# A change to a kernel

A Trainium2 kernel in Tile. Each change is traced through the code before it is run; then its result is given, and at the end why.

## The inputs

From the reference program:

~~~python
D_MODEL = 1024
BATCH = 1
SEQ = 1024
DEPTH = 1
HG_HEADS = 8
HG_EXPAND = 128
HG_KEY_DIM = HG_HEADS * HG_EXPAND
HG_VAL_DIM = D_MODEL
HG_HEAD_V = HG_VAL_DIM // HG_HEADS
HG_CHUNK = 64
ATT_Q_HEADS = 16
ATT_KV_HEADS = 4
ATT_HEAD_DIM = 64
ATT_GROUP = ATT_Q_HEADS // ATT_KV_HEADS
ATT_WIDTH = ATT_Q_HEADS * ATT_HEAD_DIM
KV_WIDTH = ATT_KV_HEADS * ATT_HEAD_DIM
WINDOW = 128
ATT_BLOCK = WINDOW
EPS = 1e-6
IN_SIZES = [
    HG_KEY_DIM,
    HG_KEY_DIM,
    HG_VAL_DIM,
    HG_VAL_DIM,
    ATT_WIDTH,
    KV_WIDTH,
    KV_WIDTH,
    ATT_WIDTH,
    D_MODEL,
    D_MODEL,
]
D_IN = sum(IN_SIZES)
SPLIT_POINTS = [int(s) for s in np.cumsum(IN_SIZES)[:-1]]
kernel_name = "hybrid_hgrn2_swa_sink_gated_block"
_drawn_inputs = setup_inputs
def setup_inputs(seed: int = 0) -> dict:
    key = jax.random.key(seed)
    ks = jax.random.split(key, 12)
    f32 = jnp.float32
    return {
        "x": jax.random.normal(ks[0], (BATCH, SEQ, D_MODEL), f32),
        "norm_w": 1.0 + 0.02 * jax.random.normal(ks[1], (DEPTH, D_MODEL), f32),
        "w_in": jax.random.normal(ks[2], (DEPTH, D_MODEL, D_IN), f32) * D_MODEL ** -0.5,
        "hgrn_lower_bound": 0.1 * jax.random.normal(ks[3], (DEPTH + 1, HG_KEY_DIM), f32),
        "hgrn_norm_w": 1.0 + 0.02 * jax.random.normal(ks[4], (DEPTH, HG_VAL_DIM), f32),
        "w_branch_hgrn": jax.random.normal(ks[5], (DEPTH, HG_VAL_DIM, D_MODEL), f32) * HG_VAL_DIM ** -0.5,
        "attn_sinks": 0.5 * jax.random.normal(ks[6], (DEPTH, ATT_Q_HEADS), f32),
        "w_branch_attn": jax.random.normal(ks[7], (DEPTH, ATT_WIDTH, D_MODEL), f32) * ATT_WIDTH ** -0.5,
        "w_out": jax.random.normal(ks[8], (DEPTH, D_MODEL, D_MODEL), f32) * D_MODEL ** -0.5,
        "final_norm_w": 1.0 + 0.02 * jax.random.normal(ks[9], (D_MODEL,), f32),
    }
def setup_inputs(seed=0):
    import zlib
    import numpy as np
    out = dict(_drawn_inputs(seed))
    spreads = {}
    factors = {'norm_w': 5.613,
     'hgrn_lower_bound': 8.0,
     'hgrn_norm_w': 28.027,
     'attn_sinks': 64.0,
     'final_norm_w': 8.117}
    for name, (base, spread) in spreads.items():
        noise = np.random.default_rng([zlib.crc32(name.encode()), seed]).standard_normal(out[name].shape)
        drawn = base * np.exp(spread * noise) if base else spread * noise
        out[name] = __import__('jax').numpy.asarray(drawn.astype(out[name].dtype))
    for name, factor in factors.items():
        out[name] = (out[name] * factor).astype(out[name].dtype)
    return out
~~~

## The kernel

This version passes the check below.

~~~python
from contextlib import ExitStack
import numpy as np
import concourse.bacc as _bacc
import concourse.bass as bass
import concourse.bass_isa as bass_isa
import concourse.tile as _tile
from concourse import mybir
from concourse._compat import with_exitstack
from concourse.bass_utils import run_bass_kernel_spmd as _run
from concourse.masks import make_identity
F32 = mybir.dt.float32
F16 = mybir.dt.float16
I32 = mybir.dt.int32
U8 = mybir.dt.uint8
AF = mybir.ActivationFunctionType
ALU = mybir.AluOpType
AX = mybir.AxisListType
PSUM = bass.MemoryType.PSUM
P = 128
T = 1024
D = 1024
KT = D // P
NB = T // P
HALF = 512
EPS = 1e-6
NEG = -3.0e38
HQ, HF, HV, HG = 0, 1024, 2048, 3072
AQ, AK, AV, AG = 4096, 5120, 5376, 5632
MH, MA = 6656, 7680
NH = 8
DH = 64
ZS = 2.0**-19
def phys(n):
    return n // 2 if n % 2 == 0 else 4 + n // 2
ROWS = np.concatenate(
    [np.arange(2 * p * P, (2 * p + 1) * P) for p in range(4)]
    + [np.arange((2 * p + 2) * P - 1, (2 * p + 1) * P - 1, -1) for p in range(4)]
)
def view(ap, off, dims):
    base = ap[:, off : off + 1]
    return bass.AP(tensor=base.tensor, offset=base.offset, ap=[base.ap[0]] + dims)
@with_exitstack
def hybrid_block(ctx: ExitStack, tc: _tile.TileContext, x, norm_w, w_in, hlb, hnw, wbh, sinks, wba, w_out, fnw, out):
    nc = tc.nc
    V, A, G, PE, SP = nc.vector, nc.scalar, nc.gpsimd, nc.tensor, nc.sync
    const = ctx.enter_context(tc.tile_pool(name="const", bufs=1))
    wp = ctx.enter_context(tc.tile_pool(name="wp", bufs=3))
    sl = ctx.enter_context(tc.tile_pool(name="sl", bufs=23))
    tiny = ctx.enter_context(tc.tile_pool(name="tiny", bufs=4))
    pj = ctx.enter_context(tc.tile_pool(name="pj", bufs=3, space=PSUM))
    sm = ctx.enter_context(tc.tile_pool(name="sm", bufs=5, space=PSUM))
    uid = [0]
    def nm(s):
        uid[0] += 1
        return f"{s}{uid[0]}"
    def slot(name, shape=None, dt=F32):
        return sl.tile(shape or [P, 1024], dt, tag="s4", name=nm(name))
    def small(name, w, dt=F32, bufs=4):
        return tiny.tile([P, w], dt, tag=f"{name}_{w}", name=nm(name), bufs=bufs)
    def bank(name, pool=None):
        pool = pool or sm
        return pool.tile([P, HALF], F32, tag="bk", name=nm(name))
    def rsqrt(out_ap, in_ap, w):
        h = small("rq_h", w)
        y = small("rq_y", w)
        t = small("rq_t", w)
        yi = small("rq_i", w, I32)
        V.tensor_scalar(yi[:], in_ap.bitcast(I32), 1, None, ALU.logical_shift_right)
        V.tensor_scalar(y[:].bitcast(I32), yi[:], -1.0, float(0x5F3759DF), ALU.mult, ALU.add)
        V.tensor_scalar(h[:], in_ap, -0.5, None, ALU.mult)
        for it in range(3):
            V.tensor_tensor(t[:], y[:], y[:], ALU.mult)
            V.tensor_tensor(t[:], t[:], h[:], ALU.mult)
            dst = out_ap if it == 2 else y[:]
            V.scalar_tensor_tensor(dst, t[:], 1.5, y[:], ALU.add, ALU.mult)
    def pow2_scale(mx, bits):
        r = small("p2_r", 1)
        u = small("p2_u", 1, I32)
        inv = small("p2_inv", 1, bufs=8)
        s = small("p2_s", 1, bufs=8)
        G.partition_all_reduce(r[:], mx, channels=P, reduce_op=bass_isa.ReduceOp.max)
        V.tensor_scalar(r[:], r[:], 1e-30, None, ALU.max)
        V.tensor_scalar(u[:], r[:].bitcast(I32), 0x7F800000, None, ALU.bitwise_and)
        V.tensor_scalar(inv[:], u[:].bitcast(F32), 2.0 ** (1 - bits), None, ALU.mult)
        V.reciprocal(s[:], inv[:])
        return s, inv
    ident = const.tile([P, P], F32, name="ident")
    make_identity(nc, ident[:])
    ones = const.tile([P, 1], F16, name="ones")
    G.memset(ones[:], 1.0)
    nw = const.tile([P, KT], F32, name="nw")
    SP.dma_start(nw[:], norm_w[0].rearrange("(k p) -> p k", p=P))
    xh = const.tile([P, KT, T], F16, name="xh")
    xl = const.tile([P, KT, T], F16, name="xl")
    class Block:
        def __init__(self, src, cols, act_inv):
            self.src, self.cols, self.act_inv = src, cols, act_inv
        def load(self):
            self.raw = wp.tile([P, KT, 256], F32, tag="raw", name=nm("raw"), bufs=2)
            SP.dma_start(self.raw[:], self.src[:, self.cols : self.cols + 256].rearrange("(k p) c -> p k c", p=P))
        def convert(self):
            mx = small("wmx", 1)
            V.tensor_reduce(mx[:], self.raw[:], axis=AX.XY, op=ALU.max, apply_absolute_value=True)
            s, inv = pow2_scale(mx[:], 14)
            self.hi = wp.tile([P, KT, 256], F16, tag="wh", name=nm("wh"), bufs=4)
            self.lo = wp.tile([P, KT, 256], F16, tag="wl", name=nm("wl"), bufs=4)
            A.activation(self.hi[:], self.raw[:], AF.Copy, scale=s[:])
            V.scalar_tensor_tensor(self.lo[:], self.raw[:], s[:], self.hi[:], ALU.mult, ALU.subtract)
            self.wscale_inv = inv
            self.c = None
        def outscale(self):
            if self.c is None:
                self.c = small("wc", 1, bufs=12)
                V.tensor_tensor(self.c[:], self.wscale_inv[:], self.act_inv()[:], ALU.mult)
            return self.c
    class Background:
        def __init__(self):
            self.gens, self.rate, self.acc, self.turn = [], 0.5, 0.0, 0
        def add(self, g):
            self.gens.append(g)
        def step(self, ns):
            self.acc = self.acc + ns * self.rate if self.gens else 0.0
            while self.acc > 0 and self.gens:
                self.acc -= self.one()
        def one(self):
            i = self.turn % len(self.gens)
            try:
                cost = next(self.gens[i])
                self.turn = i + 1
                return cost
            except StopIteration:
                self.gens.pop(i)
                self.turn = i
                return 0.0
        def drain(self):
            while self.gens:
                self.one()
    bg = Background()
    PASSES = ((0, 0), (0, 1), (1, 0))
    def mm_T(ps, blk, ci, act, t0):
        n = 0
        for wi, ai in PASSES:
            w = (blk.hi, blk.lo)[wi]
            for k in range(KT):
                PE.matmul(
                    ps, w[:, k, ci * P : (ci + 1) * P], act(ai, k, t0, HALF), start=(n == 0), stop=(n == 3 * KT - 1)
                )
                n += 1
            bg.step(1710)
    def mm_tok(ps, blk, act, t0, n0=0, ncol=256):
        n = 0
        for wi, ai in PASSES:
            w = (blk.hi, blk.lo)[wi]
            for k in range(KT):
                PE.matmul(
                    ps, act(ai, k, t0, P), w[:, k, n0 : n0 + ncol], start=(n == 0), stop=(n == 3 * KT - 1)
                )
                n += 1
    def xact(ai, k, t0, n):
        return (xh, xl)[ai][:, k, t0 : t0 + n]
    todo = []
    def unit_block(blk, body):
        todo.append((blk, body))
    xinv = []
    def xinv_get():
        return xinv[0]
    nmx = small("nmx", 1)
    V.tensor_reduce(nmx[:], nw[:], axis=AX.X, op=ALU.max, apply_absolute_value=True)
    sx, sxi = pow2_scale(nmx[:], 10)
    sxi_c = const.tile([P, 1], F32, name="sxi_c")
    V.tensor_copy(sxi_c[:], sxi[:])
    xinv.append(sxi_c)
    nws = const.tile([P, KT], F32, name="nws")
    V.tensor_scalar(nws[:], nw[:], sx[:], None, ALU.mult)
    blocks = []
    heads = [dict() for _ in range(NH)]
    ohT, oaT = [None] * NH, [None] * NH
    tmp_tiles = {}
    def half_tmp(name, dt=F32, bufs=3):
        return tiny.tile([P, HALF], dt, tag=name, name=nm(name), bufs=bufs)
    lbc = const.tile([P, NH], F32, name="lbc")
    oml = const.tile([P, NH], F32, name="oml")
    hn = const.tile([P, NH], F32, name="hn")
    snk = const.tile([P, 16], F32, name="snk")
    amask = const.tile([P, 2, 256], F32, name="amask")
    lmask = {}
    sc_bufs = []
    def setup_small():
        l0 = small("l0", NH)
        l1 = small("l1", NH)
        m = small("lm", NH)
        SP.dma_start(l0[:], hlb[0].rearrange("(h p) -> p h", p=P))
        SP.dma_start(l1[:], hlb[1].rearrange("(h p) -> p h", p=P))
        SP.dma_start(hn[:], hnw[0].rearrange("(h p) -> p h", p=P))
        SP.dma_start(snk[:], sinks.broadcast_to([P, 16]))
        V.tensor_tensor(m[:], l0[:], l1[:], ALU.max)
        V.tensor_tensor(l0[:], l0[:], m[:], ALU.subtract)
        V.tensor_tensor(l1[:], l1[:], m[:], ALU.subtract)
        A.activation(l0[:], l0[:], AF.Exp)
        A.activation(l1[:], l1[:], AF.Exp)
        V.tensor_tensor(m[:], l0[:], l1[:], ALU.add)
        V.reciprocal(m[:], m[:])
        V.tensor_tensor(lbc[:], l0[:], m[:], ALU.mult)
        V.tensor_scalar(oml[:], lbc[:], -1.0, 1.0, ALU.mult, ALU.add)
        for c in (1, 2, 4, 8, 16, 32, 64):
            f = small("mk", P)
            G.memset(f[:], 1.0)
            J = 64 // c
            fv = f[:].rearrange("p (j e i) -> p j e i", j=J, e=2)
            G.affine_select(fv, fv, [[-2 * c, J], [-c, 2], [0, c]], ALU.is_ge, 0.0, base=0, channel_multiplier=1)
            G.affine_select(fv, fv, [[2 * c, J], [c, 2], [0, c]], ALU.is_ge, 0.0, base=c - 1, channel_multiplier=-1)
            mk = const.tile([P, HALF], U8, name=f"lmask{c}")
            V.tensor_copy(
                mk[:].rearrange("p (m t) -> p m t", m=4),
                f[:].rearrange("p (o t) -> p o t", o=1).broadcast_to([P, 4, P]),
            )
            lmask[c] = mk
        G.memset(amask[:], 0.0)
        m0, m1 = amask[:, 0], amask[:, 1]
        G.affine_select(m0[:, 0:P], m0[:, 0:P], [[-1, P]], ALU.is_ge, NEG, base=0, channel_multiplier=1)
        G.affine_select(m0[:, P:256], m0[:, P:256], [[-1, P]], ALU.is_ge, NEG, base=P - 2, channel_multiplier=-1)
        G.affine_select(m1[:, 0:P], m1[:, 0:P], [[1, P]], ALU.is_ge, NEG, base=-P, channel_multiplier=1)
        G.affine_select(m1[:, P:256], m1[:, P:256], [[1, P]], ALU.is_ge, NEG, base=0, channel_multiplier=-1)
        for i in range(2):
            s = slot("sc")
            G.memset(s[:], 0.0)
            sc_bufs.append(s)
    def load_x(i):
        xt = slot("xt")
        SP.dma_start(xt[:], x[0, i * P : (i + 1) * P, :])
        return xt
    def norm_x(xt):
        junk = slot("xj")
        ss = small("xss", 1)
        A.activation(junk[:], xt[:], AF.Square, accum_out=ss[:])
        V.tensor_scalar(ss[:], ss[:], 1.0 / D, EPS, ALU.mult, ALU.add)
        r = small("xr", 1)
        rsqrt(r[:], ss[:], 1)
        V.tensor_scalar(xt[:], xt[:], r[:], None, ALU.mult)
    def transpose_x(tiles, half):
        for k in range(KT):
            ps = bank("xT")
            for j in range(4):
                PE.transpose(ps[:, j * P : (j + 1) * P], tiles[j][:, k * P : (k + 1) * P], ident[:])
            dst = slice(half * HALF, (half + 1) * HALF)
            A.activation(xh[:, k, dst], ps[:], AF.Copy, scale=nws[:, k : k + 1])
            V.scalar_tensor_tensor(xl[:, k, dst], ps[:], nws[:, k : k + 1], xh[:, k, dst], ALU.mult, ALU.subtract)
    def u_hf(h0):
        def body(blk):
            c = blk.outscale()
            for i in range(2):
                h = h0 + i
                f, k = slot("f"), slot("k")
                heads[h].update(f=f, k=k)
            for half in range(2):
                for i in range(2):
                    h = h0 + i
                    sli = slice(half * HALF, (half + 1) * HALF)
                    ps = bank("pf", pj)
                    mm_T(ps[:], blk, i, xact, half * HALF)
                    sg = half_tmp("sg", bufs=5)
                    A.activation(sg[:], ps[:], AF.Sigmoid, scale=c[:])
                    f, k = heads[h]["f"], heads[h]["k"]
                    V.tensor_scalar(f[:, sli], sg[:], oml[:, h : h + 1], lbc[:, h : h + 1], ALU.mult, ALU.add)
                    V.tensor_scalar(k[:, sli], f[:, sli], -1.0, 1.0, ALU.mult, ALU.add)
        return body
    def silu_from(ps, c, dst):
        sg = half_tmp("sg", bufs=5)
        A.activation(sg[:], ps[:], AF.Sigmoid, scale=c[:])
        V.scalar_tensor_tensor(dst, ps[:], c[:], sg[:], ALU.mult, ALU.mult)
    def u_hq(h0):
        def body(blk):
            c = blk.outscale()
            for i in range(2):
                heads[h0 + i]["q"] = slot("q")
            for half in range(2):
                for i in range(2):
                    ps = bank("pq", pj)
                    mm_T(ps[:], blk, i, xact, half * HALF)
                    sg = half_tmp("sg", bufs=5)
                    A.activation(sg[:], ps[:], AF.Sigmoid, scale=c[:])
                    q = heads[h0 + i]["q"][:, half * HALF : (half + 1) * HALF]
                    V.scalar_tensor_tensor(q, ps[:], ZS, sg[:], ALU.mult, ALU.mult)
            kap = const.tile([P, 2], F32, name=f"kap{h0}")
            V.tensor_scalar(kap[:, 0:1], c[:], 1.0 / ZS, None, ALU.mult)
            V.tensor_scalar(kap[:, 1:2], kap[:, 0:1], kap[:, 0:1], 1.0 / P, ALU.mult, ALU.mult)
            heads[h0]["kap"] = heads[h0 + 1]["kap"] = kap
        return body
    def tok_units(blk, dsts):
        c = blk.outscale()
        for tp in range(NB // 2):
            ps = bank("pv", pj)
            psv = ps[:].rearrange("p (t n) -> p t n", t=2)
            for i in range(2):
                mm_tok(psv[:, i], blk, xact, (2 * tp + i) * P)
                bg.step(2780)
            for j in range(2):
                A.activation(dsts[j][:, 2 * tp : 2 * tp + 2, :], psv[:, :, j * P : (j + 1) * P], AF.Copy, scale=c[:])
    def u_hv(h0):
        def body(blk):
            for i in range(2):
                heads[h0 + i]["v"] = slot("v", [P, NB, P])
            tok_units(blk, [heads[h0]["v"], heads[h0 + 1]["v"]])
            for i in range(2):
                bg.add(hgrn(h0 + i))
        return body
    def hgrn(h):
        hd = heads[h]
        q, k, f, v, kap = hd["q"], hd["k"], hd["f"], hd["v"], hd["kap"]
        sc = sc_bufs[h % 2]
        qk = slot("qk")
        G.tensor_tensor(qk[:], q[:], k[:], ALU.mult)
        G.tensor_tensor(q[:], q[:], f[:], ALU.mult)
        qkp = slot("qkp", [P, 2, T], F16)
        A.activation(qkp[:, 0], qk[:], AF.Copy)
        V.tensor_tensor(qkp[:, 1], qk[:], qkp[:, 0], ALU.subtract)
        yield 0
        ptot = slot("pt")
        prod, off = f, 0
        for c in (1, 2, 4, 8, 16, 32, 64):
            n = 256 // c
            km = tiny.tile([P, HALF], F32, tag="km", name=nm("km"), bufs=2)
            kdims = [[HALF + c, 2], [2 * c, n], [1, c]]
            qdims = [[HALF - c, 2], [2 * c, n], [1, c]]
            A.activation(view(km, 0, [[c, 2], [2 * c, n], [1, c]]), view(k, 0, kdims), AF.Copy)
            yield 0
            lv = bank("lv")
            for m in range(4):
                PE.matmul(
                    lv[:, m * P : (m + 1) * P].rearrange("p (j e i) -> p j e i", e=2, i=c),
                    km[:, m * P : (m + 1) * P],
                    view(q, m * P + c, [[2 * c, 64 // c], [HALF - c, 2], [1, c]]),
                    start=True,
                    stop=True,
                )
            pdims = [[c, 2], [2 * c, n], [1, c]]
            V.copy_predicated(view(sc, c, qdims), view(lmask[c], 0, pdims), view(lv, 0, pdims))
            po = off if c > 1 else 0
            nb = HALF // c
            G.tensor_tensor(
                view(q, c, qdims), view(q, c, qdims), view(prod, po, [[nb + 1, 2], [2, n], [0, c]]), ALU.mult
            )
            V.tensor_tensor(
                view(k, 0, kdims), view(k, 0, kdims), view(prod, po + 1, [[nb - 1, 2], [2, n], [0, c]]), ALU.mult
            )
            noff = off + 2 * nb if c > 1 else 0
            G.tensor_tensor(
                ptot[:, noff : noff + nb], view(prod, po, [[2, nb]]), view(prod, po + 1, [[2, nb]]), ALU.mult
            )
            prod, off = ptot, noff
            yield 880
        dp = bank("dp")
        for c in range(NB):
            for e in range(2):
                PE.matmul(dp[:, c : c + 1], qkp[:, e, c * P : (c + 1) * P], ones[:], start=(e == 0), stop=(e == 1))
        diag = small("diag", NB)
        V.tensor_copy(diag[:], dp[:, 0:NB])
        kt = slot("kt", [P, NB, P])
        for b in range(2):
            ps = bank("ktp")
            for j in range(4):
                PE.transpose(ps[:, j * P : (j + 1) * P], k[:, (4 * b + j) * P : (4 * b + j + 1) * P], ident[:])
            A.activation(kt[:, 4 * b : 4 * b + 4, :], ps[:].rearrange("p (j d) -> p j d", j=4), AF.Copy)
            yield 450 + 220
        st = slot("st", [P, NB, P])
        ub = [bank("up"), bank("up")]
        def u_of(n):
            b, j = divmod(phys(n), 4)
            return ub[b][:, j * P : (j + 1) * P]
        for b in range(2):
            for j in range(4 - b):
                PE.matmul(ub[b][:, j * P : (j + 1) * P], kt[:, 4 * b + j], v[:, 4 * b + j], start=True, stop=True)
            yield 880
        V.tensor_copy(st[:, 1], u_of(0))
        for n in range(1, NB - 1):
            pn = prod[:, off + phys(n) : off + phys(n) + 1]
            V.scalar_tensor_tensor(st[:, n + 1], st[:, n], pn, u_of(n), ALU.mult, ALU.add)
        yield 0
        o = slot("o", [P, NB, P])
        ss = small("oss", NB)
        for b in range(2):
            ps = bank("op")
            for j in range(4):
                p = 4 * b + j
                n = 2 * j + b
                po_ = ps[:, j * P : (j + 1) * P]
                PE.matmul(po_, sc[:, p * P : (p + 1) * P], v[:, p], start=True, stop=(n == 0))
                if n > 0:
                    PE.matmul(po_, q[:, p * P : (p + 1) * P], st[:, n], start=False, stop=True)
                if j == 1:
                    yield 880
            for j in range(4):
                p = 4 * b + j
                V.scalar_tensor_tensor(
                    o[:, p], v[:, p], diag[:, p : p + 1], ps[:, j * P : (j + 1) * P], ALU.mult, ALU.add
                )
                junk = tiny.tile([P, P], F32, tag="junk", name=nm("junk"), bufs=2)
                A.activation(junk[:], o[:, p], AF.Square, accum_out=ss[:, p : p + 1])
            yield 880
        V.tensor_scalar(ss[:], ss[:], kap[:, 1:2], EPS, ALU.mult, ALU.add)
        rs = small("ors", NB)
        rsqrt(rs[:], ss[:], NB)
        V.tensor_scalar(rs[:], rs[:], kap[:, 0:1], None, ALU.mult)
        G.tensor_tensor(o[:], o[:], rs[:].rearrange("p (c o) -> p c o", o=1).broadcast_to([P, NB, P]), ALU.mult)
        yield 300
        yield 300
        ohT[h] = slot("ohT")
        for b in range(2):
            ps = bank("oT")
            for j in range(4):
                PE.transpose(ps[:, j * P : (j + 1) * P], o[:, 4 * b + j], ident[:])
            A.activation(ohT[h][:, b * HALF : (b + 1) * HALF], ps[:], AF.Copy, scale=hn[:, h : h + 1])
            yield 450
    kk = [None] * 4
    va = [None, None]
    ainv = {}
    def u_ak(blk):
        c = blk.outscale()
        ainv["k"] = const.tile([P, 1], F32, name="akc")
        V.tensor_scalar(ainv["k"][:], c[:], 0.125 / ZS / ZS, None, ALU.mult)
        for g in range(4):
            kk[g] = slot("kk", [P, 2, T], F16)
        for half in range(2):
            sli = slice(half * HALF, (half + 1) * HALF)
            for j in range(2):
                ps = bank("pk", pj)
                mm_T(ps[:], blk, j, xact, half * HALF)
                for e in range(2):
                    g = 2 * j + e
                    rows = slice(e * DH, (e + 1) * DH)
                    for d in range(2):
                        A.activation(kk[g][d * DH : (d + 1) * DH, 0, sli], ps[rows], AF.Copy, scale=ZS)
                    for d in range(2):
                        V.scalar_tensor_tensor(
                            kk[g][d * DH : (d + 1) * DH, 1, sli], ps[rows], ZS, kk[g][rows, 0, sli], ALU.mult,
                            ALU.subtract,
                        )
    def u_av(blk):
        c = blk.outscale()
        ainv["v"] = const.tile([P, 1], F32, name="avc")
        V.tensor_scalar(ainv["v"][:], c[:], 2.0**-14 / ZS, None, ALU.mult)
        for e in range(2):
            va[e] = slot("va", [P, NB, 256], F16)
        for tp in range(NB // 2):
            ps = bank("pv", pj)
            psv = ps[:].rearrange("p (t n) -> p t n", t=2)
            for i in range(2):
                mm_tok(psv[:, i], blk, xact, (2 * tp + i) * P)
                bg.step(2780)
            A.activation(va[0][:, 2 * tp : 2 * tp + 2, :], psv, AF.Copy, scale=ZS)
            V.scalar_tensor_tensor(
                va[1][:, 2 * tp : 2 * tp + 2, :], psv, ZS, va[0][:, 2 * tp : 2 * tp + 2, :], ALU.mult, ALU.subtract
            )
    def u_aq(r):
        def body(blk):
            c = blk.outscale()
            qsc = const.tile([P, 1], F32, name=f"qsc{r}")
            V.tensor_tensor(qsc[:], c[:], ainv["k"][:], ALU.mult)
            qs = [slot("qs", [P, 2, T], F16) for _ in range(2)]
            for half in range(2):
                sli = slice(half * HALF, (half + 1) * HALF)
                for a in range(2):
                    ps = bank("paq", pj)
                    mm_T(ps[:], blk, a, xact, half * HALF)
                    for e in range(2):
                        rows, other = slice(e * DH, (e + 1) * DH), slice((1 - e) * DH, (2 - e) * DH)
                        A.activation(qs[a][rows, e, sli], ps[rows], AF.Copy, scale=ZS)
                        V.scalar_tensor_tensor(
                            qs[a][other, e, sli], ps[rows], ZS, qs[a][rows, e, sli], ALU.mult, ALU.subtract
                        )
            bg.add(attention(r, qs, qsc))
        return body
    def attention(r, qs, qsc):
        oaT[2 * r], oaT[2 * r + 1] = slot("oaT"), slot("oaT")
        sk = snk[:, 4 * r : 4 * r + 4]
        pend = None
        for n in range(NB + 1):
            nxt = None
            if n < NB:
                own = phys(n)
                kbs = [own] if n == 0 else sorted([own, phys(n - 1)])
                nk = P * len(kbs)
                step = P * (kbs[-1] - kbs[0]) or P
                mx = small("amx", 4)
                s = slot("as", [P, 4, 256])
                for a in range(2):
                    ps = bank("as")
                    for e in range(2):
                        i = 2 * a + e
                        dst = ps[:, e * 256 : e * 256 + nk]
                        for w in range(2):
                            PE.matmul(
                                dst.rearrange("p (b k) -> p b k", k=P),
                                qs[a][:, e, own * P : (own + 1) * P],
                                view(kk[r][:, w], kbs[0] * P, [[step, len(kbs)], [1, P]]),
                                start=(w == 0),
                                stop=(w == 1),
                            )
                    for e in range(2):
                        i = 2 * a + e
                        V.tensor_tensor_reduce(
                            s[:, i, 0:nk], ps[:, e * 256 : e * 256 + nk], amask[:, n % 2, 0:nk], qsc[:], NEG, ALU.add,
                            ALU.max, mx[:, i : i + 1],
                        )
                    yield 430
                nm_ = small("anm", 4)
                es = small("aes", 4)
                dn = small("adn", 4)
                V.tensor_tensor(mx[:], mx[:], sk, ALU.max)
                V.tensor_scalar(nm_[:], mx[:], -1.0, None, ALU.mult)
                V.tensor_tensor(es[:], sk, mx[:], ALU.subtract)
                for i in range(4):
                    A.activation(
                        s[:, i, 0:nk], s[:, i, 0:nk], AF.Exp, bias=nm_[:, i : i + 1], accum_out=dn[:, i : i + 1]
                    )
                A.activation(es[:], es[:], AF.Exp)
                V.tensor_tensor(dn[:], dn[:], es[:], ALU.add)
                V.reciprocal(dn[:], dn[:])
                V.tensor_scalar(dn[:], dn[:], ainv["v"][:], None, ALU.mult)
                nxt = (own, kbs, s, dn)
            if pend is not None:
                pown, kbs, p, dn = pend
                pT = slot("pT", [P, 2, 2, HALF], F16)
                for b in range(len(kbs)):
                    ps = bank("pTp")
                    for i in range(4):
                        PE.transpose(ps[:, i * P : (i + 1) * P], p[:, i, b * P : (b + 1) * P], ident[:])
                    A.activation(pT[:, 0, b], ps[:], AF.Copy, scale=2.0**14)
                    V.scalar_tensor_tensor(pT[:, 1, b], ps[:], 2.0**14, pT[:, 0, b], ALU.mult, ALU.subtract)
                    yield 450
                ps = bank("pv")
                for i in range(4):
                    terms = [(b, pi, vi) for b in range(len(kbs)) for pi, vi in PASSES]
                    for t, (b, pi, vi) in enumerate(terms):
                        PE.matmul(
                            ps[:, i * DH : (i + 1) * DH],
                            pT[:, pi, b, i * P : (i + 1) * P],
                            va[vi][:, kbs[b], r * DH : (r + 1) * DH],
                            start=(t == 0),
                            stop=(t == len(terms) - 1),
                        )
                o = tiny.tile([P, 256], F32, tag="ao", name=nm("ao"), bufs=2)
                V.tensor_tensor(
                    o[:].rearrange("p (i d) -> p i d", i=4),
                    ps[:, 0:256].rearrange("p (i d) -> p i d", i=4),
                    dn[:].rearrange("p (i o) -> p i o", o=1).broadcast_to([P, 4, DH]),
                    ALU.mult,
                )
                yield 860
                ps2 = bank("oaT")
                for g in range(2):
                    PE.transpose(ps2[:, g * P : (g + 1) * P], o[:, g * P : (g + 1) * P], ident[:])
                for g in range(2):
                    V.tensor_copy(oaT[2 * r + g][:, pown * P : (pown + 1) * P], ps2[:, g * P : (g + 1) * P])
                yield 220
            pend = nxt
    gmx = {}
    def u_gate(store, key, i0):
        def body(blk):
            c = blk.outscale()
            if key not in gmx:
                gmx[key] = const.tile([P, KT], F32, name=f"gmx_{key}")
            for half in range(2):
                for i in range(2):
                    ps = bank("pg", pj)
                    mm_T(ps[:], blk, i, xact, half * HALF)
                    z = half_tmp("gz", bufs=2)
                    silu_from(ps, c, z[:])
                    dst = store[i0 + i][:, half * HALF : (half + 1) * HALF]
                    G.tensor_tensor(dst, dst, z[:], ALU.mult)
            for i in range(2):
                V.tensor_reduce(
                    gmx[key][:, i0 + i : i0 + i + 1], store[i0 + i][:], axis=AX.X, op=ALU.max,
                    apply_absolute_value=True,
                )
        return body
    split = {}
    def split_branch(store, key):
        m = small("bmx", 1)
        V.tensor_reduce(m[:], gmx[key][:], axis=AX.X, op=ALU.max)
        s, inv = pow2_scale(m[:], 14)
        ic = const.tile([P, 1], F32, name=f"inv_{key}")
        V.tensor_copy(ic[:], inv[:])
        parts = []
        for i in range(KT):
            hl = slot("hl", [P, 2, 2, HALF], F16)
            src = store[i][:].rearrange("p (f t) -> p f t", f=2)
            A.activation(hl[:, :, 0], src, AF.Copy, scale=s[:])
            V.scalar_tensor_tensor(hl[:, :, 1], src, s[:], hl[:, :, 0], ALU.mult, ALU.subtract)
            parts.append(hl)
        split[key] = (parts, ic)
    def bact(key):
        def get(ai, k, t0, n):
            half, o = divmod(t0, HALF)
            return split[key][0][k][:, half, ai, o : o + n]
        return get
    merged = [None] * KT
    mmx = [None, None]
    sgs = {}
    def merge_step(name, blk, d0, half):
        c = blk.outscale()
        act = {"mh": xact, "ma": xact, "yh": bact("h"), "ya": bact("a")}[name]
        sli = slice(half * HALF, (half + 1) * HALF)
        for i in range(2):
            ps = bank("pm", pj)
            mm_T(ps[:], blk, i, act, half * HALF)
            if name in ("mh", "ma"):
                sgs[half, i] = half_tmp("sg", bufs=5)
                A.activation(sgs[half, i][:], ps[:], AF.Sigmoid, scale=c[:])
            elif name == "yh":
                V.scalar_tensor_tensor(merged[d0 + i][:, sli], ps[:], c[:], sgs[half, i][:], ALU.mult, ALU.mult)
            else:
                z = half_tmp("gz", bufs=2)
                V.scalar_tensor_tensor(z[:], ps[:], c[:], sgs[half, i][:], ALU.mult, ALU.mult)
                m = merged[d0 + i][:, sli]
                G.tensor_tensor(m, m, z[:], ALU.add)
                V.tensor_reduce(
                    mmx[half][:, d0 + i : d0 + i + 1], m, axis=AX.X, op=ALU.max, apply_absolute_value=True
                )
    def u_merge(name, d0):
        def body(blk):
            if name == "yh":
                for i in range(2):
                    merged[d0 + i] = slot("mg")
            for half in range(2):
                merge_step(name, blk, d0, half)
        return body
    mh_, ml_ = [None] * 2, [None] * 2
    minv = [None, None]
    def split_merged(half):
        m = small("mmx", 1)
        V.tensor_reduce(m[:], mmx[half][:], axis=AX.X, op=ALU.max)
        s, inv = pow2_scale(m[:], 14)
        ic = const.tile([P, 1], F32, name=f"minv{half}")
        V.tensor_copy(ic[:], inv[:])
        minv[half] = ic
        sli = slice(half * HALF, (half + 1) * HALF)
        mh_[half] = []
        for kk in range(KT):
            hl = split["h"][0][kk][:, half]
            A.activation(hl[:, 0], merged[kk][:, sli], AF.Copy, scale=s[:])
            V.scalar_tensor_tensor(hl[:, 1], merged[kk][:, sli], s[:], hl[:, 0], ALU.mult, ALU.subtract)
            mh_[half].append(hl)
    def mact(ai, k, t0, n):
        half, o = divmod(t0, HALF)
        return mh_[half][k][:, ai, o : o + n]
    xt = [load_x(i) for i in range(4)]
    seq = []
    for h0 in range(0, NH, 2):
        seq.append((Block(w_in[0], HF + h0 * P, xinv_get), u_hf(h0)))
        seq.append((Block(w_in[0], HQ + h0 * P, xinv_get), u_hq(h0)))
        seq.append((Block(w_in[0], HV + h0 * P, xinv_get), u_hv(h0)))
    seq.append((Block(w_in[0], AK, xinv_get), u_ak))
    seq.append((Block(w_in[0], AV, xinv_get), u_av))
    n_att = len(seq)
    for r in range(4):
        seq.append((Block(w_in[0], AQ + 256 * r, xinv_get), u_aq(r)))
        seq.append((Block(w_in[0], HG + 256 * r, xinv_get), u_gate(ohT, "h", 2 * r)))
    n_gate_h = len(seq)
    inv_h = lambda: split["h"][1]
    inv_a = lambda: split["a"][1]
    def gate_a(r):
        seq.append((Block(w_in[0], AG + 256 * r, xinv_get), u_gate(oaT, "a", 2 * r)))
    def merges(d0, names):
        for name in names:
            src, col, inv = {
                "mh": (w_in[0], MH, xinv_get),
                "yh": (wbh[0], 0, inv_h),
                "ma": (w_in[0], MA, xinv_get),
                "ya": (wba[0], 0, inv_a),
            }[name]
            seq.append((Block(src, col + d0 * P, inv), u_merge(name, d0)))
    gate_a(0)
    gate_a(1)
    merges(0, ("mh", "yh"))
    n_last_round = len(seq)
    gate_a(2)
    gate_a(3)
    n_gate_a = len(seq)
    merges(0, ("ma", "ya"))
    for d0 in (2, 4):
        merges(d0, ("mh", "yh", "ma", "ya"))
    n_last = len(seq)
    merges(6, ("mh", "yh", "ma", "ya"))
    n_out = len(seq)
    for i in range(4):
        seq.append((Block(w_out[0], i * 256, None), None))
    n_load, n_conv = [0], [0]
    def loads(upto):
        while n_load[0] < min(upto, len(seq)):
            seq[n_load[0]][0].load()
            n_load[0] += 1
    def converts(upto):
        while n_conv[0] < min(upto, len(seq)):
            loads(n_conv[0] + 1)
            seq[n_conv[0]][0].convert()
            n_conv[0] += 1
    loads(1)
    xt2 = [load_x(i) for i in range(4, 8)]
    loads(2)
    for t in xt:
        norm_x(t)
    converts(1)
    transpose_x(xt, 0)
    for t in xt2:
        norm_x(t)
    transpose_x(xt2, 1)
    setup_small()
    for half in range(2):
        mmx[half] = const.tile([P, KT], F32, name=f"mmx{half}")
    for i in range(n_last):
        blk, body = seq[i]
        loads(i + 3)
        converts(i + 2)
        bg.rate = 0.45 if i < n_att else 0.6
        if i == n_att:
            bg.drain()
        if i == n_last_round:
            bg.drain()
        body(blk)
        if i + 1 == n_gate_h:
            split_branch(ohT, "h")
        if i + 1 == n_gate_a:
            split_branch(oaT, "a")
    converts(n_out)
    loads(n_out + 2)
    for i in range(2):
        merged[6 + i] = slot("mg")
    for half in range(2):
        for e, name in enumerate(("mh", "yh", "ma", "ya")):
            merge_step(name, seq[n_last + e][0], 6, half)
            if half == 1:
                converts(n_out + e + 1)
                loads(n_out + e + 3)
        split_merged(half)
    fw = slot("fw")
    SP.dma_start(fw[:], fnw.rearrange("(o d) -> o d", o=1).broadcast_to([P, D]))
    for half in range(2):
        xr, ss = [], []
        for j in range(4):
            tb = 4 * half + j
            t = slot("xr")
            SP.dma_start(t[:], x[0, tb * P : (tb + 1) * P, :])
            xr.append(t)
            ss.append(small("fss", 2, bufs=8))
        occ = []
        for e in range(4):
            cc = small("occ", 1, bufs=8)
            V.tensor_tensor(cc[:], seq[n_out + e][0].wscale_inv[:], minv[half][:], ALU.mult)
            occ.append(cc)
        yf = [slot("yf") for _ in range(4)]
        for n in range(2):
            for j in range(4):
                tb = 4 * half + j
                ps = bank("po", pj)
                for e in range(2):
                    mm_tok(ps[:, e * 256 : (e + 1) * 256], seq[n_out + 2 * n + e][0], mact, tb * P)
                for e in range(2):
                    sli = slice(n * HALF + e * 256, n * HALF + (e + 1) * 256)
                    V.scalar_tensor_tensor(
                        xr[j][:, sli], ps[:, e * 256 : (e + 1) * 256], occ[2 * n + e][:], xr[j][:, sli], ALU.mult,
                        ALU.add,
                    )
                sli = slice(n * HALF, (n + 1) * HALF)
                junk = half_tmp("gz", bufs=2)
                A.activation(junk[:], xr[j][:, sli], AF.Square, accum_out=ss[j][:, n : n + 1])
                G.tensor_tensor(yf[j][:, sli], xr[j][:, sli], fw[:, sli], ALU.mult)
                if n == 1:
                    sq = small("fsq", 1)
                    V.tensor_tensor(sq[:], ss[j][:, 0:1], ss[j][:, 1:2], ALU.add)
                    V.tensor_scalar(sq[:], sq[:], 1.0 / D, EPS, ALU.mult, ALU.add)
                    rr = small("fr", 1)
                    rsqrt(rr[:], sq[:], 1)
                    A.activation(yf[j][:, 0:HALF], yf[j][:, 0:HALF], AF.Copy, scale=rr[:])
                    V.tensor_scalar(yf[j][:, HALF:], yf[j][:, HALF:], rr[:], None, ALU.mult)
                    SP.dma_start(out[0, tb * P : (tb + 1) * P, :], yf[j][:])
ORDER = (
    "x",
    "norm_w",
    "w_in",
    "hgrn_lower_bound",
    "hgrn_norm_w",
    "w_branch_hgrn",
    "attn_sinks",
    "w_branch_attn",
    "w_out",
    "final_norm_w",
)
def kernel(**inputs):
    arrays = {n: np.asarray(inputs[n]) for n in ORDER}
    arrays["x"] = np.ascontiguousarray(arrays["x"][:, ROWS])
    nc = _bacc.Bacc("TRN2", target_bir_lowering=False, num_devices=1)
    args = [
        nc.dram_tensor(f"in_{n}_dram", a.shape, mybir.dt.from_np(a.dtype), kind="ExternalInput").ap()
        for n, a in arrays.items()
    ]
    out = nc.dram_tensor("out_0_dram", arrays["x"].shape, F32, kind="ExternalOutput").ap()
    with _tile.TileContext(nc, schedule_with_timeline_sim=True) as tc:
        hybrid_block(tc, *args, out)
    nc.finalize()
    res = _run(nc, [{f"in_{n}_dram": a for n, a in arrays.items()}], core_ids=[0])
    got = res.results[0]["out_0_dram"]
    y = np.empty_like(got)
    y[:, ROWS] = got
    return y
~~~

## The check

Each version is built for the chip and then run in the instruction-level simulator with its race detector on. The run must end, and the outputs must be finite and agree with the reference within bounds. A version can fail by a data race, a semaphore race, a deadlock, NaN or inf, wrong values, a read of memory that it has not written, or a refusal by the build. The simulator fills memory that was never written with NaN and refuses most reads of bytes that still belong to an earlier tile. Tile gives a tile its slot at its first write; tiles of one tag take their slots in the order in which the code first writes them, while other ready work may be reordered; a deadlock over slots is found when the kernel is built.

## Change 1, to the kernel above

~~~diff
--- before.py
+++ after.py
@@ -45,7 +45,7 @@
     V, A, G, PE, SP = nc.vector, nc.scalar, nc.gpsimd, nc.tensor, nc.sync
     const = ctx.enter_context(tc.tile_pool(name="const", bufs=1))
     wp = ctx.enter_context(tc.tile_pool(name="wp", bufs=3))
-    sl = ctx.enter_context(tc.tile_pool(name="sl", bufs=23))
+    sl = ctx.enter_context(tc.tile_pool(name="sl", bufs=25))
     tiny = ctx.enter_context(tc.tile_pool(name="tiny", bufs=4))
     pj = ctx.enter_context(tc.tile_pool(name="pj", bufs=3, space=PSUM))
     sm = ctx.enter_context(tc.tile_pool(name="sm", bufs=5, space=PSUM))
@@ -102,8 +102,8 @@
             mx = small("wmx", 1)
             V.tensor_reduce(mx[:], self.raw[:], axis=AX.XY, op=ALU.max, apply_absolute_value=True)
             s, inv = pow2_scale(mx[:], 14)
-            self.hi = wp.tile([P, KT, 256], F16, tag="wh", name=nm("wh"), bufs=4)
-            self.lo = wp.tile([P, KT, 256], F16, tag="wl", name=nm("wl"), bufs=4)
+            self.hi = wp.tile([P, KT, 256], F16, tag="wh", name=nm("wh"), bufs=3)
+            self.lo = wp.tile([P, KT, 256], F16, tag="wl", name=nm("wl"), bufs=3)
             A.activation(self.hi[:], self.raw[:], AF.Copy, scale=s[:])
             V.scalar_tensor_tensor(self.lo[:], self.raw[:], s[:], self.hi[:], ALU.mult, ALU.subtract)
             self.wscale_inv = inv
@@ -636,10 +636,10 @@
         minv[half] = ic
         sli = slice(half * HALF, (half + 1) * HALF)
         mh_[half] = []
-        for kk in range(KT):
-            hl = split["h"][0][kk][:, half]
-            A.activation(hl[:, 0], merged[kk][:, sli], AF.Copy, scale=s[:])
-            V.scalar_tensor_tensor(hl[:, 1], merged[kk][:, sli], s[:], hl[:, 0], ALU.mult, ALU.subtract)
+        for kc in range(KT):
+            hl = split["a"][0][kc][:, half]
+            A.activation(hl[:, 0], merged[kc][:, sli], AF.Copy, scale=s[:])
+            V.scalar_tensor_tensor(hl[:, 1], merged[kc][:, sli], s[:], hl[:, 0], ALU.mult, ALU.subtract)
             mh_[half].append(hl)
     def mact(ai, k, t0, n):
         half, o = divmod(t0, HALF)
@@ -650,38 +650,45 @@
         seq.append((Block(w_in[0], HF + h0 * P, xinv_get), u_hf(h0)))
         seq.append((Block(w_in[0], HQ + h0 * P, xinv_get), u_hq(h0)))
         seq.append((Block(w_in[0], HV + h0 * P, xinv_get), u_hv(h0)))
+    inv_h = lambda: split["h"][1]
+    inv_a = lambda: split["a"][1]
+    def gate(key, r):
+        col, store = (HG, ohT) if key == "h" else (AG, oaT)
+        seq.append((Block(w_in[0], col + 256 * r, xinv_get), u_gate(store, key, 2 * r)))
+    def merge(name, d0):
+        src, col, inv = {
+            "mh": (w_in[0], MH, xinv_get),
+            "yh": (wbh[0], 0, inv_h),
+            "ma": (w_in[0], MA, xinv_get),
+            "ya": (wba[0], 0, inv_a),
+        }[name]
+        seq.append((Block(src, col + d0 * P, inv), u_merge(name, d0)))
+    gate("h", 0)
+    gate("h", 1)
+    gate("h", 2)
     seq.append((Block(w_in[0], AK, xinv_get), u_ak))
+    n_heads = len(seq)
+    gate("h", 3)
+    n_gate_h = len(seq)
     seq.append((Block(w_in[0], AV, xinv_get), u_av))
+    for d0 in range(0, KT, 2):
+        merge("mh", d0)
+        merge("yh", d0)
     n_att = len(seq)
     for r in range(4):
         seq.append((Block(w_in[0], AQ + 256 * r, xinv_get), u_aq(r)))
-        seq.append((Block(w_in[0], HG + 256 * r, xinv_get), u_gate(ohT, "h", 2 * r)))
-    n_gate_h = len(seq)
-    inv_h = lambda: split["h"][1]
-    inv_a = lambda: split["a"][1]
-    def gate_a(r):
-        seq.append((Block(w_in[0], AG + 256 * r, xinv_get), u_gate(oaT, "a", 2 * r)))
-    def merges(d0, names):
-        for name in names:
-            src, col, inv = {
-                "mh": (w_in[0], MH, xinv_get),
-                "yh": (wbh[0], 0, inv_h),
-                "ma": (w_in[0], MA, xinv_get),
-                "ya": (wba[0], 0, inv_a),
-            }[name]
-            seq.append((Block(src, col + d0 * P, inv), u_merge(name, d0)))
-    gate_a(0)
-    gate_a(1)
-    merges(0, ("mh", "yh"))
+    gate("a", 0)
+    gate("a", 1)
+    gate("a", 2)
     n_last_round = len(seq)
-    gate_a(2)
-    gate_a(3)
+    gate("a", 3)
     n_gate_a = len(seq)
-    merges(0, ("ma", "ya"))
-    for d0 in (2, 4):
-        merges(d0, ("mh", "yh", "ma", "ya"))
+    for d0 in range(0, KT - 2, 2):
+        merge("ma", d0)
+        merge("ya", d0)
     n_last = len(seq)
-    merges(6, ("mh", "yh", "ma", "ya"))
+    merge("ma", KT - 2)
+    merge("ya", KT - 2)
     n_out = len(seq)
     for i in range(4):
         seq.append((Block(w_out[0], i * 256, None), None))
@@ -712,10 +719,8 @@
         blk, body = seq[i]
         loads(i + 3)
         converts(i + 2)
-        bg.rate = 0.45 if i < n_att else 0.6
-        if i == n_att:
-            bg.drain()
-        if i == n_last_round:
+        bg.rate = 0.45 if i < n_att else 0.8
+        if i in (n_heads, n_last_round):
             bg.drain()
         body(blk)
         if i + 1 == n_gate_h:
@@ -724,56 +729,52 @@
             split_branch(oaT, "a")
     converts(n_out)
     loads(n_out + 2)
-    for i in range(2):
-        merged[6 + i] = slot("mg")
     for half in range(2):
-        for e, name in enumerate(("mh", "yh", "ma", "ya")):
-            merge_step(name, seq[n_last + e][0], 6, half)
-            if half == 1:
-                converts(n_out + e + 1)
-                loads(n_out + e + 3)
+        for e, name in enumerate(("ma", "ya")):
+            merge_step(name, seq[n_last + e][0], KT - 2, half)
+            if half == 0 and e == 0:
+                converts(n_out + 1)
+                loads(n_out + 3)
+            elif half == 1:
+                converts(n_out + 2 + e)
+                loads(n_out + 4)
         split_merged(half)
     fw = slot("fw")
     SP.dma_start(fw[:], fnw.rearrange("(o d) -> o d", o=1).broadcast_to([P, D]))
-    for half in range(2):
-        xr, ss = [], []
-        for j in range(4):
-            tb = 4 * half + j
-            t = slot("xr")
-            SP.dma_start(t[:], x[0, tb * P : (tb + 1) * P, :])
-            xr.append(t)
-            ss.append(small("fss", 2, bufs=8))
-        occ = []
-        for e in range(4):
-            cc = small("occ", 1, bufs=8)
-            V.tensor_tensor(cc[:], seq[n_out + e][0].wscale_inv[:], minv[half][:], ALU.mult)
-            occ.append(cc)
-        yf = [slot("yf") for _ in range(4)]
-        for n in range(2):
-            for j in range(4):
-                tb = 4 * half + j
-                ps = bank("po", pj)
-                for e in range(2):
-                    mm_tok(ps[:, e * 256 : (e + 1) * 256], seq[n_out + 2 * n + e][0], mact, tb * P)
-                for e in range(2):
-                    sli = slice(n * HALF + e * 256, n * HALF + (e + 1) * 256)
-                    V.scalar_tensor_tensor(
-                        xr[j][:, sli], ps[:, e * 256 : (e + 1) * 256], occ[2 * n + e][:], xr[j][:, sli], ALU.mult,
-                        ALU.add,
-                    )
-                sli = slice(n * HALF, (n + 1) * HALF)
-                junk = half_tmp("gz", bufs=2)
-                A.activation(junk[:], xr[j][:, sli], AF.Square, accum_out=ss[j][:, n : n + 1])
-                G.tensor_tensor(yf[j][:, sli], xr[j][:, sli], fw[:, sli], ALU.mult)
-                if n == 1:
-                    sq = small("fsq", 1)
-                    V.tensor_tensor(sq[:], ss[j][:, 0:1], ss[j][:, 1:2], ALU.add)
-                    V.tensor_scalar(sq[:], sq[:], 1.0 / D, EPS, ALU.mult, ALU.add)
-                    rr = small("fr", 1)
-                    rsqrt(rr[:], sq[:], 1)
-                    A.activation(yf[j][:, 0:HALF], yf[j][:, 0:HALF], AF.Copy, scale=rr[:])
-                    V.tensor_scalar(yf[j][:, HALF:], yf[j][:, HALF:], rr[:], None, ALU.mult)
-                    SP.dma_start(out[0, tb * P : (tb + 1) * P, :], yf[j][:])
+    xr, ss, yf = [], [], []
+    for tb in range(NB):
+        t = slot("xr")
+        SP.dma_start(t[:], x[0, tb * P : (tb + 1) * P, :])
+        xr.append(t)
+        ss.append(small("fss", 2, bufs=8))
+    for n in range(2):
+        if n == 1:
+            converts(n_out + 4)
+        for tb in range(NB):
+            half = tb // 4
+            ps = bank("po", pj)
+            for e in range(2):
+                mm_tok(ps[:, e * 256 : (e + 1) * 256], seq[n_out + 2 * n + e][0], mact, tb * P)
+            for e in range(2):
+                sli = slice(n * HALF + e * 256, n * HALF + (e + 1) * 256)
+                cc = small("occ", 1, bufs=8)
+                V.tensor_tensor(cc[:], seq[n_out + 2 * n + e][0].wscale_inv[:], minv[half][:], ALU.mult)
+                V.scalar_tensor_tensor(
+                    xr[tb][:, sli], ps[:, e * 256 : (e + 1) * 256], cc[:], xr[tb][:, sli], ALU.mult, ALU.add
+                )
+            sli = slice(n * HALF, (n + 1) * HALF)
+            y = half_tmp("gz", bufs=2)
+            A.activation(y[:], xr[tb][:, sli], AF.Square, accum_out=ss[tb][:, n : n + 1])
+            G.tensor_tensor(xr[tb][:, sli], xr[tb][:, sli], fw[:, sli], ALU.mult)
+            if n == 1:
+                sq = small("fsq", 1)
+                V.tensor_tensor(sq[:], ss[tb][:, 0:1], ss[tb][:, 1:2], ALU.add)
+                V.tensor_scalar(sq[:], sq[:], 1.0 / D, EPS, ALU.mult, ALU.add)
+                rr = small("fr", 1)
+                rsqrt(rr[:], sq[:], 1)
+                A.activation(xr[tb][:, 0:HALF], xr[tb][:, 0:HALF], AF.Copy, scale=rr[:])
+                V.tensor_scalar(xr[tb][:, HALF:], xr[tb][:, HALF:], rr[:], None, ALU.mult)
+                SP.dma_start(out[0, tb * P : (tb + 1) * P, :], xr[tb][:])
 ORDER = (
     "x",
     "norm_w",
~~~

### Trace

1. Hunks in order.
- `sl` bufs 23 to 25; tags `wh` and `wl` 4 to 3.
- `split_merged` overwrites `split["a"]` tiles instead of `split["h"]` tiles; loop name is now `kc`.
- `seq` is reordered: head gates after the heads, AK, last head gate, AV, all mh/yh, then four AQ blocks back to back, gates a, then ma/ya.
- The background rate is 0.8 after `n_att`; drains are at `n_heads` and `n_last_round`.
- The tail merges only ma/ya for d0=6; converts and loads are re-timed.
- The output stage is n-outer over eight `xr` tiles; `yf` is gone and `xr` is scaled in place.

2. Space. `sl` gains 2 x 4096 = 8192 bytes; `wh` and `wl` lose 4096 each. Net is zero per partition.

3. Weight buffers at three. In the loop, `converts(i + 2)` leaves blocks i and i+1 live. In the tail, ma, ya and out0 hold three. out1 follows the last ma use, out2 the last ya use, and out3 waits for `n == 1`, after out0's last use. Raw tiles: out0/out1, then out2 after out0 converts, then out3 after out1 converts. `p2_inv` takes six tiles from out0 on, under 8. This closes.

4. Indices: heads 0-11, gates h 12-14, AK 15, `n_heads`=16 (gate h3), AV 17, mh/yh 18-25, `n_att`=26, AQ 26-29, gates a 30-32, `n_last_round`=33.

5. Is `ohT` written before its gates read it? One `hgrn` costs 6160+1340+1760+3520+600+900 = 14280, a pair 28560. Three bodies give (20520+20520+22240) x 0.45 = 28476, and the last yields run once 28110 is passed. The deficit grows 84, 168, 252, so heads 0-5 are done after body 11. Heads 6 and 7 are drained before body 16. Closed.

6. `split_merged` on "a". With half 0, `hl = split["a"][0][kc][:, half]` overwrites only half 0 after ya half 0 was traced; ya half 1 reads the other half. No fault.

7. `s4` slots before attention. After body 16: `hl` 8, `kk` 4. AV adds 2, merges add 8: 22. After body 25 the "h" split is dead, leaving merged 8 + kk 4 + va 2 = 14.

8. Slots in attention. One group costs 8x860 + 1530 + 7x1980 = 22270 over 47 yields. Each AQ body gives 12 steps of 1710 x 0.8 = 1368, or 16416, so a group is unfinished when the next is added. How many slots do overlapping groups need? Within a group, yields 1-7 cover n=0,1; each n from 2 to 7 takes six: QK, QK, pT, pT, PV, oaT.

9. Body 27: group 0 alone reaches yield 36 (17230), acc = -814. Peak is 14 + qs 4 + oaT 2 + 3 = 23. Fits.

10. Body 28: group 1 goes first. At the first `qs` write, group 0 is at yield 40 with its QK finished, so kk[0] and its qs are dead. The count is 23, then 25 at the second `qs` tile, with group 0 at 44 and group 1 at 9. Fits exactly. Group 0 ends; group 1 finishes the body at yield 23, acc = -128.

11. Body 29, group 2 first. Held throughout: merged 8, kk[1..3] 3, va 2, oaT[0..3] 4, qs of group 1 2, qs of group 2 2 = 21. After three steps group 1 is at yield 27 (s4, s5) and group 2 at yield 5 (s1, pT0): 25. Its s0 is dead, because the transposes come before the first write of `pT`. Then `A.activation(qs[a][rows, e, sli], ...)` wants a slot for group 3's first qs: 26 in code order.

12. Can reordering save it? The PV matmuls of group 2 (yield 6) need only a PSUM bank, so pT0 may be freed early. The qs tile then fits. Group 1's pT4 comes next; the b=1 transposes of s4 can also run early and free s4: 25 again. That point alone is not fatal.

13. Next first writes, at group 2's yield 7: `V.tensor_copy(oaT[2 * r + g]...)` for oaT[4] and oaT[5]. pT4 can be freed by its PV matmuls. Left: 21 + qs3[0] + s5 + s1 + oaT[4] + oaT[5] = 26 against 25. merged waits for ya, which needs later `hl` slots; oaT[0..3] wait for gates and the same split; qs and kk of group 1 are needed for n=6,7, which write later `s` tiles; qs2, qs3 and va likewise.

14. Could s5 or s1 go by early transposes? Banks of `sm` (five, one tag) are also first written in code order. Held: the `oaT` bank of group 2 with its second copy blocked; group 2's two `as` banks of n=2, whose `tensor_tensor_reduce` writes the unallocated s2; group 1's first `as` bank of n=6, bound for s6; then the `pTp` bank with s1's b=0 transposes, whose activation needs an unallocated pT. That is five. The b=1 transposes of s1, and all transposes of s5, need a sixth bank. Nothing is released, so the wait is a cycle.

15. Does the result hang on exact yield phases? Independently, once group 1 has finished and groups 2 and 3 both run: merged 8 + kk 2 + va 2 + oaT 8 + qs 4 = 24, plus at least one `s` tile for each group = 26. The old order put a gate block after each AQ block: 2 x 12312 = 24624 exceeds 22270, so groups did not overlap there. That resolves why 23 slots served.

16. Gates a. Budgets put groups 0, 1 and 2 complete before bodies 30, 31 and 32; group 2's margin is about 1200 in cost, and the reads come another 4104 later. The drain covers group 3. Values in trace order look right.

17. Output stage. Eight `xr` + `fw` + eight `hl` of "a" = 17, with merged released after `split_merged`. `G.tensor_tensor` on `xr` follows the Square read of the same slice, and SBUF operands are legal for GpSimd. `fss` uses 8 of 8. `mact` reads halves that were written. No fault here.

18. Weighing: space, weight rotation, head order and the output stage close. The overlap of attention groups needs a 26th `s4` slot whose release depends on tiles allocated later, and the five PSUM banks block the early transposes. This is expected to surface as a slot deadlock while the kernel is built, before any value is computed.

Verdict before the run: it deadlocks (chance of passing: 8 in 100).

### Result

The version deadlocked.

~~~text
DeadlockException: Deadlock detected!
Tile oaT1164_7508 (needed by I-7710, InstTensorCopy from kernel.py::554) is waiting for a slot of tag 's4' of pool 'sl' (bufs=25); all of that tag's slots are held by as1176_7580, as1179_7589, kk758_4610, kk759_4611, kk760_4612, mg841_5306, mg842_5307, mg873_5558, mg874_5559, mg905_5810, mg906_5811, mg937_6062, mg938_6063, oaT1071_6950, oaT1072_6951, oaT1163_7507, oaT971_6341, oaT972_6342, qs1068_6939, qs1069_6940, qs1160_7496, qs968_6330, qs969_6331, va810_4956, va811_4957.
Tile as1214_7811 (needed by I-7812, InstMatmult from kernel.py::492) is waiting for a slot of tag 'bk' of pool 'sm' (bufs=5); all of that tag's slots are held by as1202_7748, as1204_7760, as1207_7769, oaT1197_7706, pTp1213_7804.
Tile wh1493_9559 (needed by I-9561, InstActivation from kernel.py::107) is waiting for a slot of tag 'wh' of pool 'wp' (bufs=3); all of that tag's slots are held by wh1256_8090, wh1351_8653, wh1444_9233.
Tile raw1521_9724 (needed by I-9725, InstDMACopy from kernel.py::100) is waiting for a slot of tag 'raw' of pool 'wp' (bufs=2); all of that tag's slots are held by raw1438_9220, raw1487_9546.
Tile pg1419_9079 (needed by I-9080, InstMatmult from kernel.py::145) is waiting for a slot of tag 'bk' of pool 'pj' (bufs=3); all of that tag's slots are held by paq1188_7645, paq1227_7933, pg1402_8947.
Tile gz1417_9074 (needed by I-9077, InstTensorScalarPtr from kernel.py::270) is waiting for a slot of tag 'gz' of pool 'tiny' (bufs=2); all of that tag's slots are held by gz1376_8819, gz1400_8942.
If the tiles on a line above must be live at the same time, raise bufs= for their tag or give some of them another tag.
  line 799, in kernel: with _tile.TileContext(nc, schedule_with_timeline_sim=True) as tc:
~~~

## Trying a fix

Steps 13 and 14 found it. `oaT1164` is the second `oaT` of group 2, the 26th tile against `bufs=25`; `as1179` and `as1176` are s1 and s5. The five `bk` holders are step 14's. A repair must end each group before the next is added.

~~~diff
--- before.py
+++ after.py
@@ -469,4 +469,5 @@
                             qs[a][other, e, sli], ps[rows], ZS, qs[a][rows, e, sli], ALU.mult, ALU.subtract
                         )
+            bg.drain()
             bg.add(attention(r, qs, qsc))
         return body
~~~

Only one attention group is ever open, still running behind the next AQ body. Tightest is AQ body 29: merged 8, kk 2, va 2, earlier oaT 4, qs 4, group 2's oaT 2, two `s` and one `pT` make 25 of 25 in code order, so earlier work can always release a slot. Group 3 under the gates needs 24. The output stage, `wh` at three included, recounts clean but was never scheduled; a fault hidden there is the remaining risk. Chance of passing: 88 in 100.

The patched version passed the check.

The run confirms that the slots close with one open group, and that the output stage and three `wh` tiles pass; it was not run on a chip. "must end each group before the next is added" is too strong: by the count, it is enough that no later group advances first. The two `s` tiles are also named the wrong way round there: in code order `as1176` is s1 of group 2 and `as1179` is s5 of group 1. The patch cures the fault and keeps the block order; it gives up overlap, in code order, between a group's tail and the body that follows the drain.

## Why change 1 failed

The rule is in the check's text: a slot is given at first write, in code order within a tag. A later group's tiles can therefore stand ahead of the ones that an earlier group needs in order to finish. Before the change, a gate block after each `u_aq` gave every group enough budget to end first.

On a chip. The build stops while the instructions are being ordered, so no program exists and nothing reaches a chip.

The trace in hindsight. The verdict before the run was right. Steps 11 to 14 decided it, and the message bears out both counts: the slots of step 13 and the five PSUM banks of step 14. Step 15's contrast with the old gate interleaving also recounts correctly. The deadlock settles the doubt in step 12 about whether early transposes could rescue the order.

The pass of the patched version supports the closures of steps 3, 5, 6 and 17, in the simulator. It also supports the value order in step 16, but not that step's margin of about 1200, which is wrong: a recount of the alternating groups leaves 1740 at the end of body 31, so the order that it argued for still holds; in the patched version groups 0 to 2 are drained by the end of body 29.

To carry over. When blocks are reordered around a budget-driven round-robin of generators, compare each generator's total cost with the budget before the next one is added. If they overlap, count the shared tag's live tiles at each first write, and the PSUM banks that early release would need.
